# A change to a kernel

A Trainium2 kernel in raw Bass. Each change is traced through the code before it is run; then its result is given, and at the end why.

## The inputs

From the reference program:

~~~python
D_MODEL = 2048
BATCH = 1
SEQ = 256
DEPTH = 1
GDN_HEADS = 8
GDN_HEAD_DIM = 128
GDN_WIDTH = GDN_HEADS * GDN_HEAD_DIM
CONV_WIDTH = 4
GDN_CHUNK = 64
MOBA_HEADS = 8
MOBA_HEAD_DIM = 128
MOBA_WIDTH = MOBA_HEADS * MOBA_HEAD_DIM
MOBA_BLOCK = 256
MOBA_TOPK = 3
MOBA_QCHUNK = 128
NORM_EPS = 1e-6
NEG_INF = -1e30
SPLITS = (3 * GDN_WIDTH, GDN_WIDTH, GDN_HEADS, GDN_HEADS, 3 * MOBA_WIDTH, MOBA_WIDTH, D_MODEL, D_MODEL)
IN_WIDTH = 3 * GDN_WIDTH + GDN_WIDTH + 2 * GDN_HEADS + 3 * MOBA_WIDTH + MOBA_WIDTH + 2 * D_MODEL
D_MIX = D_MODEL
ROPE_THETA = 10000.0
RMS_EPS = 1e-6
NEG_INF_2 = -1e30
TINY = 1e-30
Q_BLOCK = 128
WIDTH_A = D_MIX // 2
HEAD_DIM_A = 128
N_HEADS_A = WIDTH_A // HEAD_DIM_A
N_KV_A = 2
GROUP_A = N_HEADS_A // N_KV_A
KV_A = N_KV_A * HEAD_DIM_A
CMP_BLOCK = 32
CMP_STRIDE = 16
CMP_HIDDEN = 256
SEL_BLOCK = 64
SEL_TOPK = 16
SEL_Q_CHUNK = 32
WIN_A = 512
FORCE_SCORE = 1e4
WIDTH_B = D_MIX - WIDTH_A
HEAD_DIM_B = 64
N_HEADS_B = WIDTH_B // HEAD_DIM_B
def setup_inputs(seed=0):
    out = dict(first_inputs(seed))
    for name, value in second_inputs(seed + 1).items():
        if name != "x":
            out[name + "_2"] = value
    return out
def setup_inputs(seed=0):
    import zlib
    import numpy as np
    out = dict(_drawn_inputs(seed))
    spreads = {}
    factors = {'cmp_k_w1_2': 3.62,
     'cmp_k_w2_2': 3.755,
     'cmp_k_pos_2': 8.0,
     'cmp_v_pos_2': 7.268,
     'sinks_2': 33.8,
     'norm_g_2': 8.0,
     'final_g_2': 32.793}
    for name, (base, spread) in spreads.items():
        noise = np.random.default_rng([zlib.crc32(name.encode()), seed]).standard_normal(out[name].shape)
        drawn = base * np.exp(spread * noise) if base else spread * noise
        out[name] = __import__('jax').numpy.asarray(drawn.astype(out[name].dtype))
    for name, factor in factors.items():
        out[name] = (out[name] * factor).astype(out[name].dtype)
    return out
~~~

## The kernel

This version passes the check below. Parts that the changes do not touch are left out, as marked.

~~~python
from contextlib import ExitStack
import numpy as np
import concourse.bass as bass
from concourse import mybir
F32 = mybir.dt.float32
F32R = mybir.dt.float32r
ALU = mybir.AluOpType
ACT = mybir.ActivationFunctionType
AXX = mybir.AxisListType.X
P = 128
SEQ = 256
NT = SEQ // P
D = 2048
KT = D // P
HEADS = 8
QUAD = 4
COLS = 512
PIECE_KT = 2
GDN_W = 1024
CONV = 4
# ... lines 21 to 26 left out
CMP_PAD = 32
CMP_RUN, CMP_EVERY = 2, 6
GATES = 24
GATE_RUNS = [(0, 3), (3, 3), (6, 3), (9, 3), (12, 2), (14, 2)]
PHASE = 512
CMP_L = 32
BLOCK = 32
# ... lines 34 to 41 left out
class Signal:
    def __init__(self, sem, name, known, step=1):
        self.sem, self.name, self.known, self.step, self.seen, self.n = sem, name, known, step, {}, 0
    def event(self, *key):
        self.n += self.step
        assert key not in self.seen, (self.name, key)
        self.seen[key] = self.n
        return self.sem, self.step
    def after(self, *key):
        if self.known is None:
            return self.sem, 1
        return self.sem, self.known[key]
class Group:
    def __init__(self, name, weight, col, lhs, kt=KT, cols=COLS, kind="proj", runs=None, pitch=None):
        self.name, self.weight, self.col, self.lhs, self.kt, self.cols, self.kind = name, weight, col, lhs, kt, cols, kind
        n = PIECE_KT * COLS // cols
        self.runs = runs or [(k, n) for k in range(0, kt, n)]
        self.pitch = pitch or cols
def groups():
# ... lines 61 to 64 left out
    def pairs(name, col):
        for s in range(2):
            out.append(Group(name + (s,), "w_in", col + s * SEQ, "h1", cols=SEQ, kind="pairs"))
    out.append(Group(("z", 0), "w_in", z, "h1"))
# ... lines 69 to 75 stand in the diff
    for h in range(2):
        for n, part in enumerate("qk"):
            pairs(("moba", part, h), mo + n * 1024 + h * COLS)
    for h in range(2):
        out.append(Group(("mz", h), "w_in", mz + h * COLS, "h1"))
    def gates(c):
        out.append(Group(("ga", c), "w_in", ga + c * COLS, "h1"))
# ... lines 83 to 110 left out
    for part in "kv":
        out.append(Group(("cmp", part), f"cmp_{part}_w1_2", 0, "blk", kt=CMP_L, cols=256, kind="cmp"))
    return out
GROUPS = groups()
PIECES = []
END = {}
# ... lines 117 to 128 left out
        END[GROUPS[_piece[0]].name] = _no
# ... lines 130 to 143 left out
def split_at(tick):
    if tick == 0 or tick >= TICKS or tick not in FULL or tick == FINAL - 2 or -3 <= tick - BORDER <= 4:
        return None
# ... lines 147 to 153 stand in the diff
        steps[tick].append(step)
    for n in range(3, KT // 2):
        at(n - 2, "x_flip", n)
    for n in range(4):
        at((4, 5, 6, 6)[n], "sq1", n)
    at(6, "small_rows")
    at(7, "norm1")
# ... lines 161 to 175 stand in the diff
                c = END[("conv", part, h, n)]
                at(c + 1, "raw_out", part, h, n)
                at(c + 2, "conv", part, h, n)
            at(c + 4, "conv_silu", part, h)
# ... lines 180 to 186 stand in the diff
        at(c + later + 1, "v_silu", h)
        at(c + later + 2 + h, "v_out", h)
    at(c + later + 1, "inv_zero")
    base = conv_end("v", 1) + 8
# ... lines 191 to 219 left out
        for part in "qk":
# ... lines 221 to 263 left out
    at(c + 2, "residual", 2, 1)
    at(c + 2, "h2_flip", 1, 1)
    at(c + 2, "h2_hi", 1, 1)
    at(c + 2, "h2_lo", 1, 1)
    at(c + 3, "y_rest")
    for t in range(NT):
# ... lines 270 to 286 stand in the diff
    at(c + 8, "rope_tables")
    def full(tick, n=0):
# ... lines 289 to 315 left out
    for n, part in enumerate("kv"):
# ... lines 317 to 336 left out
        tick.sort(key=lambda step: (step[0], step[-1]) not in (("att", 1), ("att", 2), ("catt", 2)))
    return steps
PLAN = plan()
def constants():
# ... lines 341 to 355 left out
    for d in (128, 64):
# ... lines 357 to 359 left out
        both = np.stack([np.concatenate([cos, cos], 1), np.concatenate([-sin, sin], 1)], 0).astype(f)
# ... lines 361 to 363 left out
def build(nc, known, ins, out):
    ctx = ExitStack()
    with ctx:
        signals = {}
        def signal(name, step=1):
# ... lines 369 to 373 left out
        ctx.enter_context(nc.sbuf_tensor("arena", [P, (end - start) // 4 - 16], F32))
# ... lines 375 to 386 left out
        h_hi, h_lo = h_both[:, 0], h_both[:, 1]
        ident = place("ident", [P, P], F32)
# ... lines 389 to 401 left out
        ones_r = place("ones_r", [P, P], F32R)
        r1_row = place("r1_row", [P, SEQ], F32)
# ... lines 404 to 411 left out
        r1, ry, r2, r3 = bit(NT), bit(NT), bit(NT), bit(NT)
        sum1, sumy, sum2, sum3 = bit(NT * 4), bit(NT * 4), bit(NT * 4), bit(NT * 4)
        tot = bit(NT)
        ba = bit(NT * 16)
        beta, g, gcum, ngcum, eg = (bit(NT * HEADS) for _ in range(5))
# ... lines 417 to 429 left out
        def arena(name, shape, dtype, kb):
            size = int(np.prod(shape[1:])) * 4
            assert R0 + kb * 1024 + size <= end, (name, kb, size, end - R0)
            return place(name, shape, dtype, R0 + int(kb * 1024))
# ... lines 434 to 453 left out
        v_late = [arena("v_raw", [P, NT, COLS], F32, 80)]
# ... lines 455 to 458 left out
        norm_rows = arena("norm_rows", [KT, P], F32, 64)
        norm_col = arena("norm_col", [P, KT], F32, 72)
        mzs = arena("mzs", [P, NT, HEADS, P], F32, 56)
        m_t = {"q": arena("mq_t", [P, HEADS, SEQ], F32, 64), "k": arena("mk_t", [P, HEADS, SEQ], F32, 72)}
        ob_hi = arena("ob_hi", [P, HEADS, SEQ], F32R, 64)
# ... lines 464 to 473 stand in the diff
        att_o = arena("att_o", [P, QUAD * P], F32, 104)
        sg = {"a": [arena(f"sga{i}", [P, NT, COLS], F32, 48 + 4 * i) for i in range(2)],
              "b": [arena(f"sgb{i}", [P, NT, COLS], F32, 88 + 4 * i) for i in range(2)]}
        merged = arena("merged", [P, NT, COLS], F32, 96)
        m_hi = arena("m_hi", [P, KT, SEQ], F32R, 16)
        m_lo = arena("m_lo", [P, KT, SEQ], F32R, 32)
# ... lines 480 to 482 left out
        norm2_col = arena("norm2_col", [P, KT], F32, 106)
# ... lines 484 to 510 left out
        acc = ctx.enter_context(nc.psum_tensor("acc", [P, 2, NT, COLS], F32))
        aux = ctx.enter_context(nc.psum_tensor("aux", [P, AUX, COLS], F32))
# ... lines 513 to 521 left out
        const_ready = signal("const_ready", 16)
# ... lines 523 to 532 left out
        used = signal("used")
        pe_did = signal("pe_did")
        act_did = signal("act_did")
        dve_did = signal("dve_did")
        pool_did = signal("pool_did")
# ... lines 538 to 557 left out
        def h2_flipped(k, t):
            n, m = k // 4, k // 2 % 2
            return aux[:, 2 * (n if n < 2 else t) + m, k % 2 * P:(k % 2 + 1) * P]
# ... lines 561 to 564 left out
        def acc_of(tick):
            return acc[:, PIECES[tick][0] % 2]
# ... lines 567 to 576 left out
        def corner(bank, rows, n, first=0):
# ... lines 578 to 602 left out
        def piece_source(no, col=None, cols=None):
            g, k0, n, _, _ = PIECES[no]
            group = GROUPS[g]
            w = ins[group.weight][0]
            col = group.col if col is None else col
            cols = group.cols if cols is None else cols
            return w[k0 * P:(k0 + n) * P, col:col + cols].rearrange("(k p) c -> p k c", p=P)
# ... lines 610 to 618 left out
        def whole(no):
            return GROUPS[PIECES[no][0]].kind == "cmp"
        @block.sync
        def _(sp):
            x = ins["x"][0].rearrange("(t p) d -> p t d", p=P)
            def load(no):
# ... lines 625 to 633 stand in the diff
                    return
                sp.dma_start(piece_view(raw_w[no % RAW_SLOTS], no), piece_source(no)).then_inc(
                    *raw_ready[no % RAW_SLOTS].event(no))
            sp.dma_start(ident[:], ins["ident"]).then_inc(*ident_ready.event(0))
            for no in range(KT // 2):
                cols = slice(2 * no * P, 2 * (no + 1) * P)
                sp.dma_start(x_in[:, :, cols], x[:, :, cols]).then_inc(*x_ready[no].event(0))
                if no == 0:
                    for k in range(PIECE_KT):
                        sp.dma_start(piece_view(raw_w[0], 0)[:, k], piece_source(0)[:, k]).then_inc(
# ... lines 644 to 646 left out
            loads = [
                (rows_in[0:96, 0], ins["conv_w"][0].rearrange("j (i c) -> (j i) c", c=P)),
                (rows_in[0:CMP_L, 1], ins["cmp_k_pos_2"][0]),
                (rows_in[CMP_L:2 * CMP_L, 1], ins["cmp_v_pos_2"][0]),
# ... lines 651 to 659 stand in the diff
            ]
            tables = [
                (below[:], ins["below"]),
                (masks[:], ins["masks"].rearrange("p (a b) -> p a b", a=2)),
                (cmask[:], ins["cmask"]),
                (fold[:, 0:2 * CMP_PAD], ins["fold"]),
# ... lines 666 to 687 left out
            for t in range(NT):
                for m in range(2):
                    cols = slice(m * COLS, (m + 1) * COLS)
# ... lines 691 to 695 left out
        def _(pool):
# ... lines 697 to 710 left out
            def norm1():
# ... lines 712 to 721 left out
            def k_scale(h):
# ... lines 723 to 729 left out
                pool.tensor_scalar(low, low, -1.0, None, ALU.mult).then_inc(*pool_did.event("k_scale", h))
            def blocks_away(h, t):
                pool.wait_ge(*dve_did.after("tri", h, t))
                for b in range(4):
# ... lines 734 to 740 stand in the diff
                        pool.wait_ge(*dve_did.after("v_tap", 0, 6))
                    pool.dma_start(v_late[j][j:P], v_late[0][0:P - j]).then_inc(*v_shifted[j].event(h, 0))
                    pool.dma_start(v_late[j][0:j, 1], v_late[0][P - j:P, 0]).then_inc(*v_shifted[j].event(h, 1))
            def inv_zero():
                pool.wait_ge(*dve_did.after("v_tap", 1, 6))
                link(pool.memset(inv_t[:], 0.0))
            def solve():
# ... lines 748 to 756 left out
                for j in range(BLOCK - 1):
                    rows, cols = j + 1, BLOCK - 1 - j
# ... lines 759 to 782 left out
            def branch(ab, c):
# ... lines 784 to 790 left out
            def y_last(t):
                pool.wait_ge(*dve_did.after("sumy", t))
                root(ry[:, t:t + 1], tot[:, t:t + 1], 1.0 / D, ("ry", t))
            def residual(n, t):
# ... lines 795 to 808 left out
            steps = {"token_out": token_out, "k_scale": k_scale, "delta_norm": delta_norm, "branch": branch, "blocks_away": blocks_away,
# ... lines 810 to 816 left out
        def _(act):
# ... lines 818 to 822 left out
            def split(no):
# ... lines 824 to 829 left out
            def scaled(dst, source, r, func, last):
                for t in range(NT):
                    i = act.activation(dst[:, t], source[:, t], func, scale=r[:, t:t + 1])
                i.then_inc(*last)
# ... lines 834 to 840 left out
            def flip(name, n, t):
# ... lines 842 to 849 left out
                act.activation(hi[:, quad(n), t * P:(t + 1) * P], source, ACT.Copy).then_inc(
                    *flip_hi.event(name, n, t))
            def x_hi(k):
                if k == 0:
                    act.wait_ge(*dve_did.after("norm_col"))
                act.wait_ge(*pe_did.after("x_flip", k))
                act.activation(x_split(h_hi, k), x_flipped(k), ACT.Copy, scale=norm_col[:, k:k + 1]).then_inc(
                    *act_did.event("x_hi", k))
            def x_flip(n):
                for k in range(2 * n, 2 * n + 2):
                    x_hi(k)
            def sq1(n):
                t = n % 2
                for m in range(n // 2 * 4, n // 2 * 4 + 4):
# ... lines 864 to 878 stand in the diff
                link(act.activation(tiles(sp1, HEADS), a3, ACT.Abs))
                link(act.activation(sp1, sp1, ACT.Exp, scale=-1.0))
                act.activation(sp1, sp1, ACT.Ln, bias=1.0).then_inc(*act_did.event("softplus"))
            def exp_gcum():
                act.wait_ge(*dve_did.after("gcum"))
                act.activation(eg, gcum, ACT.Exp)
                act.activation(tail, tail, ACT.Exp).then_inc(*act_did.event("eg"))
            def raw_out(part, h, s):
                c = END[("conv", part, h, s)]
                act.wait_ge(*used.after(c))
                if (part, h) == ("q", 0):
                    act.wait_ge(*act_did.after("sq1", 3))
                else:
                    act.wait_ge(*dve_did.after("conv", *before_qk(part, h), s))
                    act.wait_ge(*act_did.after("tap", *before_qk(part, h), s))
                act.activation(raw[:, 2 * s:2 * s + 2], pairs_of(c)[:, :, 1], ACT.Copy).then_inc(
                    *act_did.event("half", "conv", part, h, s))
            def m_out(part, h, s):
                c = END[("moba", part, h, s)]
                act.wait_ge(*used.after(c))
                if (part, h, s) == ("q", 0, 0):
                    act.wait_ge(*dve_did.after("v_tap", 1, 6))
                act.activation(m_t[part][:, two(h, s)], pairs_of(c)[:, :, 1], ACT.Copy).then_inc(
                    *act_did.event("half", "moba", part, h, s))
            def conv(part, h, n):
# ... lines 904 to 907 left out
                for i in range(2 * n, 2 * n + 2):
                    tap = act.activation(cv[:, i], raw[:, i], ACT.Copy,
                                         scale=conv_w[:, CONV - 1, first + i:first + i + 1])
                tap.then_inc(*act_did.event("tap", part, h, n))
# ... lines 912 to 923 stand in the diff
                act.activation(v, v, ACT.Silu).then_inc(*act_did.event("v_silu", h))
            def token_out(part, h):
# ... lines 926 to 930 left out
                if part == "k":
                    act.activation(k_tok[:, 0, quad(h)], aux[:, 2].rearrange("p (i c) -> p i c", c=P),
                                   ACT.Copy).then_inc(*act_did.event("k_tok", h))
# ... lines 934 to 958 left out
            def z_out(h):
# ... lines 960 to 963 left out
                for t in range(NT):
                    i = act.activation(zs[:, t, quad(h)], a[:, t].rearrange("p (i c) -> p i c", c=P), ACT.Silu,
                                       scale=r1[:, t:t + 1])
                i.then_inc(*act_did.event("z", h))
            def m_v_(h):
# ... lines 969 to 972 left out
                for t in range(NT):
                    i = act.activation(m_v[:, t, quad(h)], a[:, t].rearrange("p (i c) -> p i c", c=P), ACT.Copy,
                                       scale=r1[:, t:t + 1])
                i.then_inc(*act_did.event("m_v", h))
            def mz_out(h):
                a = acc_of(END[("mz", h)])
                act.wait_ge(*used.after(END[("mz", h)]))
                for t in range(NT):
                    i = act.activation(mzs[:, t, quad(h)], a[:, t].rearrange("p (i c) -> p i c", c=P), ACT.Silu,
                                       scale=r1[:, t:t + 1])
# ... lines 983 to 1003 left out
            def gate_out(ab, c):
                a = acc_of(END[("g" + ab, c)])
                act.wait_ge(*used.after(END[("g" + ab, c)]))
# ... lines 1007 to 1009 left out
            def y_out(c):
                a = acc_of(END[("wo", c)])
                act.wait_ge(*used.after(END[("wo", c)]))
                for t in range(NT):
                    if t:
                        act.wait_ge(*dve_did.after("y_out", c, t))
                    squares([(a[:, t], sumy[:, t * 4 + c:t * 4 + c + 1])], ("y_out", c, t))
            def y_last(t):
                if t == 0:
                    act.wait_ge(*pe_did.after("wo_half"))
# ... lines 1020 to 1032 stand in the diff
                cols = slice(n * COLS, (n + 1) * COLS)
                squares([(x2[:, t, cols], sum2[:, t * 4 + n:t * 4 + n + 1]) for t in range(NT)], ("sq2", n))
            def head_gates():
                act.wait_ge(*dve_did.after("rope_read", "kvb", NT - 1))
# ... lines 1037 to 1118 left out
            def tail_(t):
                cols = slice(3 * COLS, D)
# ... lines 1121 to 1125 left out
                act.activation(y, y, ACT.Copy, scale=r3[:, t:t + 1]).then_inc(*act_did.event("finish", t))
# ... lines 1127 to 1129 left out
            act.dma_start(norm_rows[:], ins["pre_norm_w"][0].rearrange("(k p) -> k p", p=P)).then_inc(*row_ready.event(0))
            act.wait_ge(*pool_did.after("ones"))
            act.activation(junk[:, 0:1], ones[:, 0:1], ACT.Copy).then_inc(*act_did.event("table"))
            act.wait_ge(*act_did.after("table"))
            def early_split(no, k):
                act.wait_ge(*(raw_half if (no, k) == (0, 0) else raw_ready[no]).after(0 if no == 0 else no))
                act.activation(piece_view(hi_w[no], no)[:, k], piece_view(raw_w[no], no)[:, k], ACT.Copy).then_inc(
# ... lines 1137 to 1139 left out
                early_split(0, k)
            for no in (1, 2):
# ... lines 1142 to 1148 stand in the diff
                     "m_v": m_v_, "mz_out": mz_out, "att": att, "flip": flip,
                     "gate_out": gate_out, "y_out": y_out, "head_gates": head_gates,
# ... lines 1151 to 1160 left out
        def _(dve):
# ... lines 1162 to 1166 left out
            def split(no):
                slot = slot_of(no)
                dve.wait_ge(*hi_ready.after(no))
                dve.tensor_tensor(piece_flat(lo_w[slot], no), piece_flat(raw_w[no % RAW_SLOTS], no),
                                  piece_flat(hi_w[slot], no).bitcast(F32), ALU.subtract).then_inc(*lo_ready.event(no))
            def flip(name, n, t):
# ... lines 1173 to 1181 left out
                    source = y_t[t][:]
                dve.wait_ge(*flip_hi.after(name, n, t))
# ... lines 1184 to 1196 stand in the diff
                dve.wait_ge(*act_did.after("softplus"))
                link(dve.tensor_scalar(beta, beta, 1.0, None, ALU.add))
# ... lines 1199 to 1206 left out
                dve.tensor_tensor(g_lo, g, g_hi[:].bitcast(F32), ALU.subtract).then_inc(*dve_did.event("g_parts"))
            def gcum_():
                dve.wait_ge(*pe_did.after("gcum"))
                link(dve.tensor_copy(gcum, aux[:, 1, 0:NT * HEADS]))
                dve.tensor_scalar(ngcum, gcum, -1.0, None, ALU.mult)
                dve.tensor_tensor(tail, aux[:, 1, NT * HEADS:NT * HEADS + HEADS], gcum[:, 0:HEADS],
                                  ALU.subtract).then_inc(*dve_did.event("gcum"))
            def x_lo(k):
                dve.wait_ge(*act_did.after("x_hi", k))
                dve.scalar_tensor_tensor(x_split(h_lo, k), x_flipped(k), norm_col[:, k:k + 1],
                                         x_split(h_hi, k).bitcast(F32), ALU.mult, ALU.subtract).then_inc(
                    *dve_did.event("x_lo", k))
            def x_flip(n):
                for k in range(2 * n, 2 * n + 2):
                    x_lo(k)
            def norm1():
                dve.wait_ge(*act_did.after("sq1", 3))
                dve.tensor_reduce(tot, tiles(sum1, 4), AXX, ALU.add).then_inc(*dve_did.event("sum1"))
            def small_rows():
                dve.wait_ge(*pe_did.after("small_rows"))
# ... lines 1227 to 1236 stand in the diff
                    last = dve.tensor_scalar(r1_diag[:, t], ident[:], r1[:, t:t + 1], None, ALU.mult)
                last.then_inc(*dve_did.event("r1_diag"))
            def r1_row_():
                dve.wait_ge(*pe_did.after("r1_row"))
                dve.tensor_copy(r1_row[:], aux[:, 2, 0:SEQ]).then_inc(*dve_did.event("r1_row"))
            def sum_pairs(to, name, key):
                c = END[name]
                dve.wait_ge(*act_did.after("half", *name))
                dve.tensor_tensor(to, to, pairs_of(c)[:, :, 0], ALU.add).then_inc(*dve_did.event(*key))
                dve.wait_ge(*dve_did.after(*key))
            def raw_out(part, h, s):
                to = raw[:, 2 * s:2 * s + 2]
                sum_pairs(to, ("conv", part, h, s), ("raw_sum", part, h, s))
                if (part, h, s) == ("q", 0, 0):
                    dve.wait_ge(*dve_did.after("r1_row"))
                dve.tensor_tensor(to, to, over_heads(r1_row[:], 2), ALU.mult).then_inc(
                    *dve_did.event("raw_out", part, h, s))
            def m_out(part, h, s):
                to = m_t[part][:, two(h, s)]
                sum_pairs(to, ("moba", part, h, s), ("m_sum", part, h, s))
                key = ("m_out", part, h) if s else ("m_half", part, h)
                dve.tensor_tensor(to, to, over_heads(r1_row[:], 2), ALU.mult).then_inc(*dve_did.event(*key))
            def conv(part, h, n):
# ... lines 1260 to 1268 left out
                last.then_inc(*dve_did.event("conv", part, h, n))
            def v_tap(h, n):
                v = v_tok[:, :, quad(h)].rearrange("p t i c -> p t (i c)")
# ... lines 1272 to 1278 stand in the diff
                    dve.wait_ge(*v_shifted[j].after(h, 1))
                    last = dve.tensor_tensor(v_late[j][:], v_late[j][:], row, ALU.mult)
                else:
                    dve.wait_ge(*dve_did.after("v_tap", h, n - 1))
                    last = dve.tensor_tensor(v, v, v_late[j][:], ALU.add)
                last.then_inc(*dve_did.event("v_tap", h, n))
            def v_out(h):
                dve.wait_ge(*act_did.after("v_silu", h))
                dve.wait_ge(*pool_did.after("k_scale", h))
# ... lines 1288 to 1453 left out
            def branch(ab, c):
# ... lines 1455 to 1467 left out
            def y_out(c):
# ... lines 1469 to 1471 left out
                cols = slice(c * COLS, (c + 1) * COLS)
# ... lines 1473 to 1477 left out
            def y_project(t):
                cols = slice(3 * COLS, D)
                dve.tensor_tensor(y1[:, t, cols], acc_of(BORDER)[:, t], post_row[:, cols], ALU.mult).then_inc(
                    *dve_did.event("y_out", 3, t))
            def y_last(t):
                dve.wait_ge(*act_did.after("y_out", 3, t))
# ... lines 1484 to 1487 left out
            def y_rest():
                y_project(1)
            def residual(n, t):
                dve.wait_ge(*pool_did.after("ry", t))
                dve.wait_ge(*dve_did.after("y_out", n, t if n == 3 else 0))
# ... lines 1493 to 1505 stand in the diff
                dve.wait_ge(*dve_did.after("norm2_col"))
            def norm2():
                dve.wait_ge(*act_did.after("sq2", 3))
# ... lines 1509 to 1515 left out
            def rope(*name):
# ... lines 1517 to 1519 left out
                dve.wait_ge(*used.after(END[name]))
# ... lines 1521 to 1551 left out
            def catt(n):
                s = cs[:].rearrange("p (i c) -> p i c", c=CMP_PAD)
                if n == 1:
                    dve.wait_ge(*pe_did.after("catt", 1))
                    both = cs[:].rearrange("p (i c) -> p i c", c=NT * CMP_PAD)
# ... lines 1557 to 1560 left out
                if n == 2:
                    dve.wait_ge(*act_did.after("cexp"))
                    both = cs[:].rearrange("p (i c) -> p i c", c=NT * CMP_PAD)
# ... lines 1564 to 1597 left out
            def y2_out(c):
# ... lines 1599 to 1602 left out
                cols = slice(c * COLS, (c + 1) * COLS)
# ... lines 1604 to 1607 left out
            def tail_(t):
                cols = slice(3 * COLS, D)
# ... lines 1610 to 1627 left out
            dve.tensor_copy(norm_col[:], aux[:, 3, 0:KT]).then_inc(*dve_did.event("norm_col"))
            dve.wait_ge(*dve_did.after("norm_col"))
            def early_split(no, k):
                dve.wait_ge(*hi_ready.after(no, k))
                dve.tensor_tensor(piece_view(lo_w[no], no)[:, k], piece_view(raw_w[no], no)[:, k],
                                  piece_view(hi_w[no], no)[:, k].bitcast(F32), ALU.subtract).then_inc(
                    *(lo_ready.event(no) if k else dve_did.event("lo_half", no)))
            for k in range(PIECE_KT):
                x_lo(k)
                early_split(0, k)
            for no in (1, 2):
# ... lines 1639 to 1652 stand in the diff
                if split_at(tick) is not None:
                    split(split_at(tick))
                for name, *args in PLAN[tick]:
                    if name in steps:
                        steps[name](*args)
        @block.tensor
        def _(pe):
            held = {b: () for b in range(AUX)}
            def take(b, *readers):
                for s, *key in held[b]:
                    pe.wait_ge(*s.after(*key))
                held[b] = readers
            def turn(to, source):
                return pe.transpose(to, source, ident[0:source.shape[0], 0:source.shape[0]])
            acc_readers = {}
            for c in range(4):
# ... lines 1669 to 1672 left out
                acc_readers[("wo", c)] = (((act_did, "y_out", c, 1), (dve_did, "y_out", c, 0)) if c < 3 else
                                          (dve_did, "y_out", c, 1))
                acc_readers[("w2", c)] = (dve_did, "x3", c)
            for h in range(2):
                acc_readers[("moba", "v", h)] = (act_did, "m_v", h)
                for s in range(2):
                    for part in "qk":
# ... lines 1680 to 1692 stand in the diff
            def wait_readers(name):
                r = acc_readers[name]
                for s, *key in (r if isinstance(r[0], tuple) else (r,)):
                    pe.wait_ge(*s.after(*key))
            filled = set()
            def h2_split(k, t):
                if ("h2", k, t) not in filled:
                    filled.add(("h2", k, t))
                    pe.wait_ge(*dve_did.after("h2_lo", k, t))
            def half_products(no, t):
                g_, k0, n, first, last = PIECES[no]
                group = GROUPS[g_]
                if first and t == 0:
                    wait_readers(GROUPS[g_ - 2].name)
# ... lines 1707 to 1726 left out
            def products(no):
# ... lines 1728 to 1760 left out
                if group.kind == "pairs":
                    for c in range(2):
                        for k in range(n):
                            cols, x = slice(c * P, (c + 1) * P), h_both[:, :, k0 + k]
# ... lines 1765 to 1797 left out
            def h2_flip(n, t):
# ... lines 1799 to 1803 left out
                last.then_inc(*pe_did.event("h2_flip", n, t))
            def norm2_col_():
                take(0, (dve_did, "norm2_col"))
                pe.wait_ge(*norm2_ready.after(0))
                turn(aux[:, 0, 0:KT], norm2_rows[:]).then_inc(*pe_did.event("norm2_col"))
            def x_flip(n):
                pe.wait_ge(*x_ready[n].after(0))
                for k in range(2 * n, 2 * n + 2):
                    take(k % AUX, (dve_did, "x_lo", k))
# ... lines 1813 to 1839 stand in the diff
                pe.wait_ge(*pool_did.after("ones"))
                pe.matmul(aux[:, 1, 0:NT * HEADS], upto[:], g, start=True, stop=True)
                pe.matmul(aux[:, 1, NT * HEADS:NT * HEADS + HEADS], ones[:], g[:, 0:HEADS], start=True,
                          stop=True).then_inc(*pe_did.event("gcum"))
            def conv_back(part, h):
                reader = {"q": (act_did, "sq", "q", h), "k": (act_did, "k_tok", h)}
# ... lines 1846 to 2030 left out
            def catt(n):
# ... lines 2032 to 2051 left out
                elif n == 4:
# ... lines 2053 to 2055 left out
                    for i in range(QUAD):
                        for g_ in range(2):
                            for t in range(NT):
                                rows = cmp_tile(g_, t)
# ... lines 2060 to 2064 left out
            def r1_row_():
# ... lines 2066 to 2070 left out
            def small_rows():
# ... lines 2072 to 2079 left out
            def early_products(no):
# ... lines 2081 to 2095 left out
                i.then_inc(*used.event(no))
                if no == 0:
                    x_flip(2)
            pe.wait_ge(*pool_did.after("ones"))
            warm(6)
            pe.wait_ge(*ident_ready.after(0))
            take(3, (dve_did, "norm_col"))
            pe.wait_ge(*row_ready.after(0))
# ... lines 2104 to 2110 stand in the diff
                     "att": att, "flip": flip, "rope_flip": rope_flip,
                     "cmp_fold": cmp_fold, "cmp_out": cmp_out, "catt": catt}
            for tick in range(TICKS + LAST):
# ... lines 2114 to 2130 left out
def kernel(**inputs):
# ... lines 2132 to 2136 left out
    for _ in range(2):
        nc = _bacc.Bacc("TRN2", target_bir_lowering=False, num_devices=1)
        ins = {n: nc.dram_tensor(f"in_{n}", a.shape, mybir.dt.from_np(a.dtype), kind="ExternalInput").ap()
# ... lines 2140 to 2144 left out
~~~

## The check

Each version is built for the chip and then run in the instruction-level simulator with its race detector on. The run must end, and the outputs must be finite and agree with the reference within bounds. A version can fail by a data race, a semaphore race, a deadlock, NaN or inf, wrong values, a read of memory that it has not written, or a refusal by the build. The simulator fills memory that was never written with NaN and refuses most reads of bytes that still belong to an earlier tile.

## Change 1, to the kernel above

~~~diff
--- before.py
+++ after.py
@@ -69,7 +69,11 @@
     for h in range(2):
         for n, part in enumerate("qk"):
             pairs(("conv", part, h), n * GDN_W + h * COLS)
-        out.append(Group(("conv", "v", h), "w_in", 2 * GDN_W + h * COLS, "h1"))
+        if h == 0:
+            out.append(Group(("conv", "v", 0, 0), "w_in", 2 * GDN_W, "h1", cols=256 + 16, runs=GATE_RUNS, pitch=320))
+            out.append(Group(("conv", "v", 0, 1), "w_in", 2 * GDN_W + 256, "h1", cols=256))
+        else:
+            out.append(Group(("conv", "v", h), "w_in", 2 * GDN_W + h * COLS, "h1"))
     out.append(Group(("z", 1), "w_in", z + COLS, "h1"))
     for h in range(2):
         out.append(Group(("moba", "v", h), "w_in", mo + 2 * 1024 + h * COLS, "h1"))
@@ -147,7 +151,7 @@
     no = FULL[FULL.index(tick) + AHEAD]
     return no if no < TICKS else None
 def conv_end(part, h):
-    return END[("conv", part, h) if part == "v" else ("conv", part, h, 1)]
+    return END[("conv", part, h) if (part, h) == ("v", 1) else ("conv", part, h, 1)]
 def plan():
     steps = [[] for _ in range(TICKS + LAST)]
     def at(tick, *step):
@@ -161,15 +165,11 @@
     at(8, "r1_diag")
     at(10, "r1_row")
     at(10, "z_out", 0)
-    at(18, "ba_split")
-    at(20, "few_rows", "ba")
-    at(21, "ba")
-    at(22, "softplus")
-    at(23, "gates")
-    at(24, "gcum")
-    at(25, "exp_gcum")
+    at(18, "ones_r")
+    for n, step in enumerate(("ba", "softplus", "gates", "gcum", "exp_gcum")):
+        at(END[("conv", "v", 0, 0)] + 1 + n, step)
     for h in range(2):
-        at(conv_end("k", h) + 8, "k_scale", h)
+        at(conv_end("k", h) + (13, 8)[h], "k_scale", h)
     for h in range(2):
         for part in "qk":
             for n in range(2):
@@ -180,7 +180,9 @@
             at(c + 5, "conv_back", part, h)
             at(c + 7, "token_out", part, h)
         c = conv_end("v", h)
-        at(c + 1, "v_raw", h)
+        if h == 0:
+            at(END[("conv", "v", 0, 0)] + 1, "v_raw", 0, 0)
+        at(c + 1, "v_raw", h, 1)
         at(c + 1, "v_shift", h)
         for n, later in enumerate(V_TICKS[h]):
             at(c + later, "v_tap", h, n)
@@ -270,17 +272,14 @@
         at(c + 3, "h2_flip", 2, t)
     at(c + 3, "split", c + 5)
     at(c + 3, "sq2", 0)
-    for t in range(NT):
-        at(c + 4, "h2_hi", 2, t)
-        at(c + 4, "h2_lo", 2, t)
+    at(c + 4, "h2_rows", 2)
     for t in range(NT):
         at(c + 4, "residual", 3, t)
     at(c + 4, "split", c + 6)
     at(c + 5, "sq2", 1)
     for t in range(NT):
         at(c + 5, "h2_flip", 3, t)
-        at(c + 6, "h2_hi", 3, t)
-        at(c + 6, "h2_lo", 3, t)
+    at(c + 6, "h2_rows", 3)
     at(c + 6, "sq2", 2)
     at(c + 6, "sq2", 3)
     at(c + 7, "norm2")
@@ -464,10 +463,7 @@
         ob_lo = arena("ob_lo", [P, HEADS, SEQ], F32R, 72)
         m_v = arena("m_v", [P, NT, HEADS, P], F32, 80)
         zs = arena("zs", [P, NT, HEADS, P], F32, 88)
-        ba_raw = arena("ba_raw", [P, KT, 16], F32, 96)
-        ba_parts = arena("ba_parts", [P, KT, 2, 16], F32R, 97.5)
         r1_diag = arena("r1_diag", [P, NT, P], F32, 101)
-        few_t = arena("few_t", [32, SEQ], F32, 101)
         junk = arena("junk", [P, COLS], F32, 104)
         att_s = arena("att_s", [P, QUAD * SEQ], F32, 96)
         att_p = arena("att_p", [P, NT, QUAD * P], F32, 100)
@@ -625,9 +621,11 @@
                 if no >= RAW_SLOTS:
                     old = no - RAW_SLOTS
                     sp.wait_ge(*(used if whole(old) else lo_ready).after(old))
-                if GROUPS[PIECES[no][0]].name == ("kvb",):
+                name = GROUPS[PIECES[no][0]].name
+                if name in (("kvb",), ("conv", "v", 0, 0)):
                     to = piece_view(raw_w[no % RAW_SLOTS], no)
-                    sp.dma_start(to[:, :, 256:256 + GATES], piece_source(no, 3584, GATES)).then_inc(
+                    col, cols = (3584, GATES) if name == ("kvb",) else (4 * GDN_W, 16)
+                    sp.dma_start(to[:, :, 256:256 + cols], piece_source(no, col, cols)).then_inc(
                         *raw_ready[no % RAW_SLOTS].event("gates", no))
                     sp.dma_start(to[:, :, 0:256], piece_source(no, None, 256)).then_inc(
                         *raw_ready[no % RAW_SLOTS].event(no))
@@ -651,9 +649,7 @@
             ]
             for n, (to, source) in enumerate(loads):
                 sp.dma_start(to, source).then_inc(*rows_ready.event(n))
-            ba_cols = ins["w_in"][0][:, 4 * GDN_W:4 * GDN_W + 16].rearrange("(k p) c -> p k c", p=P)
-            narrow = [(ba_raw[:, k:k + 4], ba_cols[:, k:k + 4]) for k in range(0, KT, 4)]
-            narrow += [
+            narrow = [
                 (dt_row, ins["dt_bias"][0].partition_broadcast(P)),
                 (alog_row, ins["a_log"][0].partition_broadcast(P)),
                 (upto[:], ins["upto"]),
@@ -734,7 +730,7 @@
                     pool.dma_start(block_scratch[0][b, t, quad(h)].rearrange("i r c -> r i c"),
                                    diagonal_block(chain[t]["wide"], b)).then_inc(*blocks_out[h][t].event(b))
             def v_shift(h):
-                pool.wait_ge(*act_did.after("v_raw", h))
+                pool.wait_ge(*act_did.after("v_raw", h, 1))
                 pool.wait_ge(*pool_did.after("v_zero", CONV - 1))
                 for j in range(1, CONV):
                     if h:
@@ -864,15 +860,11 @@
                     act.wait_ge(*x_ready[m].after(0))
                 squares([(x_in[:, t, c * COLS:(c + 1) * COLS], sum1[:, t * 4 + c:t * 4 + c + 1])
                          for c in range(n // 2 * 2, n // 2 * 2 + 2)], ("sq1", n))
-            def ba_split():
-                act.wait_ge(*const_ready.after(6))
-                act.activation(ba_parts[:, :, 0], ba_raw[:], ACT.Copy).then_inc(*act_did.event("ba_hi"))
+            def ones_r_():
                 act.activation(ones_r[:], ones[:], ACT.Copy).then_inc(*act_did.event("ones_r"))
-            def few_rows(key):
-                act.wait_ge(*pe_did.after("few_rows", key))
-                act.activation(few_t[:], aux[0:32, 0, 0:SEQ], ACT.Copy).then_inc(*act_did.event("few_rows", key))
             def softplus():
                 act.wait_ge(*dve_did.after("ba"))
+                act.wait_ge(*const_ready.after(2))
                 b3, a3 = tiles(ba, 16)[:, :, 0:HEADS], tiles(sp0, HEADS)
                 act.activation(tiles(beta, HEADS), b3, ACT.Exp, scale=-1.0)
                 act.activation(nexp, alog_row, ACT.Exp)
@@ -912,12 +904,16 @@
             def conv_silu(part, h):
                 act.wait_ge(*dve_did.after("conv", part, h, 1))
                 act.activation(silu_of(part, h), cv[:], ACT.Silu).then_inc(*act_did.event("silu", part, h))
-            def v_raw(h):
-                c = END[("conv", "v", h)]
+            def v_raw(h, s):
+                if h:
+                    c, cols, width = END[("conv", "v", 1)], slice(0, COLS), COLS
+                    act.wait_ge(*dve_did.after("v_tap", 0, 6))
+                else:
+                    c, cols, width = END[("conv", "v", 0, s)], slice(256 * s, 256 * (s + 1)), 256
                 act.wait_ge(*used.after(c))
-                if h:
-                    act.wait_ge(*dve_did.after("v_tap", 0, 6))
-                scaled(v_late[0], acc_of(c), r1, ACT.Copy, act_did.event("v_raw", h))
+                if (h, s) == (0, 0):
+                    act.wait_ge(*dve_did.after("ba"))
+                scaled(v_late[0][:, :, cols], acc_of(c)[:, :, 0:width], r1, ACT.Copy, act_did.event("v_raw", h, s))
             def v_silu(h):
                 act.wait_ge(*dve_did.after("v_tap", h, 6))
                 v = v_tok[:, :, quad(h)]
@@ -1020,13 +1016,20 @@
                 else:
                     act.wait_ge(*used.after(BORDER - 2))
                 squares([(acc_of(BORDER)[:, t], sumy[:, t * 4 + 3:t * 4 + 4])], ("y_out", 3, t))
+            def h2_hi_pair(k, t):
+                for k in (k, k + 1):
+                    last = act.activation(h_hi[:, k, t * P:(t + 1) * P], h2_flipped(k, t), ACT.Copy,
+                                          scale=norm2_col[:, k:k + 1])
+                last.then_inc(*act_did.event("h2_hi", k, t))
             def h2_hi(n, t):
                 act.wait_ge(*pe_did.after("h2_flip", n, t))
-                for k in range(4 * n, 4 * n + 4):
-                    last = act.activation(h_hi[:, k, t * P:(t + 1) * P], h2_flipped(k, t), ACT.Copy,
-                                          scale=norm2_col[:, k:k + 1])
-                    if k % 2:
-                        last.then_inc(*act_did.event("h2_hi", k, t))
+                for k in (4 * n, 4 * n + 2):
+                    h2_hi_pair(k, t)
+            def h2_rows(n):
+                for k in (4 * n, 4 * n + 2):
+                    for t in range(NT):
+                        act.wait_ge(*pe_did.after("h2_flip", n, t))
+                        h2_hi_pair(k, t)
             def sq2(n):
                 for t in range(NT):
                     act.wait_ge(*dve_did.after("x2", n, t))
@@ -1142,7 +1145,7 @@
                 x_flip(no)
                 for k in range(PIECE_KT):
                     early_split(no, k)
-            steps = {"x_flip": x_flip, "sq1": sq1, "few_rows": few_rows, "ba_split": ba_split, "softplus": softplus, "exp_gcum": exp_gcum, "sq2": sq2, "split": split, "y_last": y_last, "h2_hi": h2_hi,
+            steps = {"x_flip": x_flip, "sq1": sq1, "ones_r": ones_r_, "softplus": softplus, "exp_gcum": exp_gcum, "sq2": sq2, "split": split, "y_last": y_last, "h2_hi": h2_hi, "h2_rows": h2_rows,
                      "raw_out": raw_out, "m_out": m_out, "conv": conv, "conv_silu": conv_silu, "v_raw": v_raw, "v_silu": v_silu,
                      "token_out": token_out, "decay": decay, "tri_flip": tri_flip,
                      "delta": delta, "delta_norm": delta_norm, "z_out": z_out,
@@ -1184,13 +1187,14 @@
                 dve.tensor_tensor(lo[at], source, hi[at].bitcast(F32), ALU.subtract).then_inc(
                     *flip_lo.event(name, n, t))
             def ba_():
-                dve.wait_ge(*pe_did.after("ba"))
+                c = END[("conv", "v", 0, 0)]
+                dve.wait_ge(*used.after(c))
                 dve.wait_ge(*pool_did.after("r1"))
                 for t in range(NT):
-                    last = dve.tensor_scalar(ba[:, t * 16:(t + 1) * 16], aux[:, 0, t * 16:(t + 1) * 16], r1[:, t:t + 1],
+                    last = dve.tensor_scalar(ba[:, t * 16:(t + 1) * 16], acc_of(c)[:, t, 256:256 + 16], r1[:, t:t + 1],
                                              None, ALU.mult)
                 link(last)
-                dve.wait_ge(*const_ready.after(6))
+                dve.wait_ge(*const_ready.after(2))
                 dve.tensor_tensor(tiles(sp0, HEADS), tiles(ba, 16)[:, :, HEADS:2 * HEADS], over_heads(dt_row, NT),
                                   ALU.add).then_inc(*dve_did.event("ba"))
             def gates():
@@ -1227,10 +1231,6 @@
                 dve.tensor_copy(conv_w[:].rearrange("p j i -> p (j i)"), aux[:, 0, 0:CONV * 24])
                 dve.tensor_copy(pos["k"][:], aux[:, 1, 0:CMP_L])
                 dve.tensor_copy(pos["v"][:], aux[:, 1, CMP_L:2 * CMP_L]).then_inc(*dve_did.event("small_rows"))
-            def ba_split():
-                dve.wait_ge(*act_did.after("ba_hi"))
-                dve.tensor_tensor(ba_parts[:, :, 1], ba_raw[:], ba_parts[:, :, 0].bitcast(F32),
-                                  ALU.subtract).then_inc(*dve_did.event("ba_lo"))
             def r1_diag_():
                 dve.wait_ge(*pool_did.after("r1"))
                 for t in range(NT):
@@ -1272,7 +1272,7 @@
                 j = (0, 3, 3, 1, 1, 2, 2)[n]
                 row = over_heads(v_rows[:, h, CONV - 1 - j], NT)
                 if n == 0:
-                    dve.wait_ge(*act_did.after("v_raw", h))
+                    dve.wait_ge(*act_did.after("v_raw", h, 1))
                     dve.wait_ge(*v_rows_ready[h].after(CONV - 1))
                     last = dve.tensor_tensor(v, v_late[0][:], row, ALU.mult)
                 elif n % 2:
@@ -1493,13 +1493,19 @@
                 cols = slice(n * COLS, (n + 1) * COLS)
                 dve.scalar_tensor_tensor(x2[:, t, cols], y1[:, t, cols], ry[:, t:t + 1], x2[:, t, cols],
                                          ALU.mult, ALU.add).then_inc(*dve_did.event("x2", n, t))
-            def h2_lo(n, t):
-                for k in range(4 * n, 4 * n + 4):
+            def h2_lo_pair(k, t):
+                dve.wait_ge(*act_did.after("h2_hi", k + 1, t))
+                for k in (k, k + 1):
                     at = (slice(None), k, slice(t * P, (t + 1) * P))
-                    if k % 2 == 0:
-                        dve.wait_ge(*act_did.after("h2_hi", k + 1, t))
                     dve.scalar_tensor_tensor(h_lo[at], h2_flipped(k, t), norm2_col[:, k:k + 1], h_hi[at].bitcast(F32),
                                              ALU.mult, ALU.subtract).then_inc(*dve_did.event("h2_lo", k, t))
+            def h2_lo(n, t):
+                for k in (4 * n, 4 * n + 2):
+                    h2_lo_pair(k, t)
+            def h2_rows(n):
+                for k in (4 * n, 4 * n + 2):
+                    for t in range(NT):
+                        h2_lo_pair(k, t)
             def norm2_col_():
                 dve.wait_ge(*pe_did.after("norm2_col"))
                 dve.tensor_copy(norm2_col[:], aux[:, 0, 0:KT]).then_inc(*dve_did.event("norm2_col"))
@@ -1639,14 +1645,14 @@
                 x_flip(no)
                 for k in range(PIECE_KT):
                     early_split(no, k)
-            steps = {"x_flip": x_flip, "norm1": norm1, "r1_diag": r1_diag_, "small_rows": small_rows, "ba_split": ba_split,
+            steps = {"x_flip": x_flip, "norm1": norm1, "r1_diag": r1_diag_, "small_rows": small_rows,
                      "norm2": norm2, "ba": ba_, "gates": gates,
                      "gcum": gcum_, "r1_row": r1_row_, "raw_out": raw_out, "m_out": m_out, "conv": conv,
                      "token_out": token_out, "v_tap": v_tap, "v_out": v_out, "gu": gu,
                      "tri": tri, "lift": lift, "pair_y": pair_y, "pair_t": pair_t,
                      "join_y": join_y, "join_t": join_t,
                      "delta": delta, "delta_norm": delta_norm, "delta_gate": delta_gate, "z_norm": z_norm, "att": att, "flip": flip,
-                     "branch": branch, "y_out": y_out, "y_last": y_last, "y_rest": y_rest, "residual": residual, "h2_lo": h2_lo, "split": split,
+                     "branch": branch, "y_out": y_out, "y_last": y_last, "y_rest": y_rest, "residual": residual, "h2_lo": h2_lo, "h2_rows": h2_rows, "split": split,
                      "norm2_col": norm2_col_, "rope_tables": rope_tables, "rope": rope,
                      "blocks": blocks, "catt": catt, "y_gate": y_gate, "y2_out": y2_out, "tail": tail_}
             for tick in range(TICKS + LAST):
@@ -1680,13 +1686,15 @@
                         acc_readers[("conv", part, h, s)] = (dve_did, "raw_sum", part, h, s)
                     for part in "qk":
                         acc_readers[("moba", part, h, s)] = (dve_did, "m_sum", part, h, s)
-                acc_readers[("conv", "v", h)] = (act_did, "v_raw", h)
                 acc_readers[("z", h)] = (act_did, "z", h)
                 acc_readers[("mz", h)] = (act_did, "mz", h)
                 acc_readers[("za", h)] = (act_did, "z2", h)
                 acc_readers[("zb", h)] = (act_did, "z2", 2 + h)
                 for name in ("qa", "qb"):
                     acc_readers[(name, h)] = (dve_did, "rope_read", name, h, NT - 1)
+            acc_readers[("conv", "v", 0, 0)] = (act_did, "v_raw", 0, 0), (dve_did, "ba")
+            acc_readers[("conv", "v", 0, 1)] = (act_did, "v_raw", 0, 1)
+            acc_readers[("conv", "v", 1)] = (act_did, "v_raw", 1, 1)
             for name in ("kcv", "ksv", "kwv", "kvb"):
                 acc_readers[(name,)] = ((dve_did, "rope_read", name, NT - 1), (act_did, "values", name))
             acc_readers[("kvb",)] += ((act_did, "head_gates"),)
@@ -1813,27 +1821,6 @@
                     for t in range(NT):
                         last = turn(x_flipped(k)[:, t], x_in[:, t, k * P:(k + 1) * P])
                     last.then_inc(*pe_did.event("x_flip", k))
-            def few_rows(key):
-                n, w = 16, ba_parts
-                take(0, (act_did, "few_rows", key))
-                pe.wait_ge(*dve_did.after(key + "_lo"))
-                for k in range(KT):
-                    both = (2 * n, w[:, k].rearrange("p b c -> p (b c)"), h_hi), (n, w[:, k, 0], h_lo)
-                    for m, (rows, w_k, x) in enumerate(both if k < KT - 1 else both[::-1]):
-                        i = pe.matmul(aux[0:rows, 0, 0:SEQ], w_k, x[:, k], start=k == 0 and m == 0,
-                                      stop=k == KT - 1 and m == 1)
-                i.then_inc(*pe_did.event("few_rows", key))
-            def few_columns(key, reader):
-                n = 16
-                take(0, (reader, key))
-                pe.wait_ge(*act_did.after("few_rows", key))
-                for t in range(NT):
-                    for b in range(2):
-                        i = pe.matmul(aux[:, 0, t * n:(t + 1) * n], few_t[0:2 * n, t * P:(t + 1) * P],
-                                      ident[0:2 * n, b * n:(b + 1) * n], start=b == 0, stop=b == 1)
-                i.then_inc(*pe_did.event(key))
-            def ba_():
-                few_columns("ba", dve_did)
             def gcum_():
                 take(1, (dve_did, "gcum"))
                 pe.wait_ge(*dve_did.after("g"))
@@ -2104,7 +2091,7 @@
             turn(aux[:, 3, 0:KT], norm_rows[:]).then_inc(*pe_did.event("norm_col"))
             x_flip(0)
             warm(2)
-            steps = {"small_rows": small_rows, "few_rows": few_rows, "ba": ba_, "gcum": gcum_, "r1_row": r1_row_, "x_flip": x_flip,
+            steps = {"small_rows": small_rows, "gcum": gcum_, "r1_row": r1_row_, "x_flip": x_flip,
                      "conv_back": conv_back, "h2_flip": h2_flip, "norm2_col": norm2_col_,
                      "gram": gram, "tri_flip": tri_flip, "pair_y": pair_y, "pair_t": pair_t,
                      "join_y": join_y, "join_t": join_t, "delta": delta,
~~~

### Trace

**Step 1, the hunks in order.**
- Groups: ("conv","v",0) becomes ("conv","v",0,0) (272 columns, GATE_RUNS, pitch 320) and ("conv","v",0,1) (256 columns).
- `conv_end`: v head 0 now ends at ("conv","v",0,1).
- Plan: the ba steps become five steps after END[v,0,0]; `ones_r` at 18; `k_scale` 0 moves from +8 to +13.
- Plan: `v_raw` gains an s index; `h2_rows` replaces the (n,t) steps for n = 2, 3.
- Arena: `ba_raw`, `ba_parts`, `few_t` go.
- SP: gate columns are loaded by a second DMA; `narrow` loses four entries.
- Pool `v_shift` and DVE `v_tap` wait on ("v_raw",h,1).
- ACT: `ones_r_`, `softplus` wait, `v_raw`, h2 pairs. DVE: `ba_` reads acc, h2 pairs.
- PE: acc readers renamed; `few_rows`, `few_columns` and `ba_` removed.

**Step 2, piece sizes.** A slot holds PIECE_KT * COLS = 1024 floats per partition. GATE_RUNS (0,3),(3,3),(6,3),(9,3),(12,2),(14,2) covers k = 0..15; 3 × 320 = 960 floats fits. The second group gets n = 1024 // 256 = 4, so (0,4),(4,4),(8,4),(12,4). Ten pieces replace eight. Output widths of 272 and 256 fit one 512-float bank.

**Step 3, are the 16 columns right and complete?** For piece (0,3): `to[:, :, 256:256 + cols]` with (4096, 16), then columns 0:256 from 2048. SPLITS puts 3072 + 1024 = 4096 before the two 8-wide fields, so 4096:4112 is both of them, as the removed `ba_cols` read. Both DMAs add 16 to one semaphore; `event(no)` comes second, so its wait value includes both full increments. An intermediate count cannot satisfy it.

**Step 4, is the gap 272..319 read unwritten?** `piece_flat` feeds DVE `split`, and its definition is left out. If it spans the pitch, the bytes come from an earlier occupant of the slot. The first z group supplies 8 pieces and four conv pair groups supply 4 each, 24 pieces of the full 1024 floats, before v(0,0). Slots of 4 KiB could not number 24 beside the rest of the printed arena with its offsets past 100 KiB. Old bytes are therefore finite, and no product names these columns.

**Step 5, acc parity and readers.** Let c = END[("conv","k",0,1)]. Then v(0,0) ends at c+6 and v(0,1) at c+10. The parity comes from `PIECES[tick][0] % 2`, so a new group shifts all uniformly. The group two after v(0,0) is ("conv","q",1,0). Its readers are `(act_did, "v_raw", 0, 0), (dve_did, "ba")`, a tuple of tuples, which `wait_readers` handles. v(0,1) and v(1) have single readers ("v_raw",0,1) and ("v_raw",1,1). Every one of these events is issued: (0,0) at c+7, (0,1) at c+11, (1,1) one tick after its end.

**Step 6, do ACT and DVE meet in one bank?** At c+7 DVE reads `acc_of(c)[:, t, 256:256 + 16]` while ACT's `v_raw(0,0)` reads columns 0:256 of the same banks. The Trainium skill's PSUM page makes that a collision even for reads at disjoint columns. ACT has `act.wait_ge(*dve_did.after("ba"))` before `scaled`, and "ba" is incremented by the sp0 add, after `link(last)`. DVE is finished with the bank. v(0,1) is written by PE in the other parity.

**Step 7, does that wait make a cycle?** In tick c+7 `ba` is appended before `token_out` and `v_raw`. DVE `ba` needs used(c+6), r1 and const_ready. DVE's own `split` precedes its steps and waits on ACT's hi. ACT's loop order is left out. In the passing code ACT's `y_out` waits on `dve_did.after("y_out", c, t)`, so ACT steps already depend on DVE steps around them. The printed lines give no cycle. Then softplus c+8, gates c+9, gcum c+10, exp_gcum c+11 run forward.

**Step 8, constants.** `narrow` is now dt_row 0, alog_row 1, upto 2; its list closes right after upto. The old index 6 was 4 + 2, so after(2) is the same entry, assuming the left-out loop still enumerates. `softplus` reads alog_row and has its own new wait. PE `gcum` reads upto after waiting on "g", which descends from "ba" and its const_ready wait. `ones_r_` reads `ones`, awaited by ACT in its preamble.

**Step 9, removed blocks.** `take(0, ...)` in the few_* steps goes; `held[0]` then keeps the small_rows reader, which the next `take(0)` will await. `pe_did "ba"`, "few_rows" and "ba_lo" have no printed waiter left. gcum's `take(1)` at c+10 comes after `small_rows` at 6, the last earlier step to take bank 1, so the reader held there is already scheduled.

**Step 10, k_scale.** For h = 0 it moves to c+13, after exp_gcum at c+11. Its waits are in left-out lines. `v_out(0)` waits on it and sits at c+10+later+2. Pool now issues `v_shift(0)` at c+11 first; that needs v_raw(0,1), made at c+11 from used(c+10). No wait points backward. For h = 1 nothing moves.

**Step 11, v buffers.** `v_raw(0,0)` writes columns 0:256 and (0,1) writes 256:512 of v_late[0]. Both go out on ACT in order and increment act_did, so waiting for ("v_raw",0,1) covers both. For h = 1 the wait on v_tap(0,6) keeps the buffer from being overwritten; that tap follows the earlier shifts and taps.

**Step 12, h2 pairs.** In `for k in (k, k + 1)` the tuple is built once: k = 8 gives 8, 9, and the event key is ("h2_hi", 9, t). `h2_lo_pair(8,t)` waits on exactly that. For n = 2 the order is (8,0) bank 0, (8,1) bank 2, (10,0) bank 1, (10,1) bank 3. ACT leaves a bank before DVE enters it, and the next ACT bank differs. For n = 3 the same order repeats with keys 13, 13, 15, 15. Could PE refill a bank early? Its `take` lines are left out, but lo(11,t) is still issued after lo(9,t), and `h2_split` waits on each (k,t). Both flips of c+3 and c+5 precede the c+4 and c+6 rows.

**Step 13, forecast.** No fault emerges from the printed lines. The riskiest new access is the two-engine read of the v(0,0) banks, closed by ACT's wait on "ba" and PE's pair of readers. Remaining doubt lies in left-out users of old names and in the split order on ACT. A pass is the likelier result.

Verdict before the run: it passes the check (chance of passing: 85 in 100).

### Result

The version passed the check. It also gave the right result on a Trainium2 chip.

## Why change 1 passed

A near version failed with a data race:

~~~text
PsumBankConflict: PSUM bank conflict (core 0): DVE READ(acc) and the earlier Activation READ(acc) both use PSUM bank 2, partitions 0-31, and nothing orders them: the earlier instruction is Activation instruction #83 and engine DVE is only synchronized with Activation instructions through #80.
Prior Instruction I-1524 : ACT Activation wait:S[used]>=30 out=[dt.float32@v_raw_113_set:[[1024, 128], [1, 256]]] in=[dt.float32@acc_set+1024:[[2048, 128], [1, 256]], 0, dt.float32@small_74_set+32:[[560, 128], [1, 1]], 0] func=ActivationFunctionType.Copy 
[cut]
~~~

From that version to this one:

~~~diff
--- before.py
+++ after.py
@@ -912,4 +912,6 @@
                     c, cols, width = END[("conv", "v", 0, s)], slice(256 * s, 256 * (s + 1)), 256
                 act.wait_ge(*used.after(c))
+                if (h, s) == (0, 0):
+                    act.wait_ge(*dve_did.after("ba"))
                 scaled(v_late[0][:, :, cols], acc_of(c)[:, :, 0:width], r1, ACT.Copy, act_did.event("v_raw", h, s))
             def v_silu(h):
~~~

The place most easily broken is the finished ("conv", "v", 0, 0) group, whose PSUM banks two engines read in the same tick. DVE's `ba_` takes `acc_of(c)[:, t, 256:256 + 16]` and ACT's `v_raw(0, 0)` takes `acc_of(c)[:, :, 0:width]`. In the near version both wait on `used` for the same piece, and the further wait of `ba_` on Pool's "r1" does not order DVE against ACT.

The Trainium skill's PSUM page says that two engines on one bank and quadrant collide, reads against reads and disjoint columns included.

The near version lacks only `act.wait_ge(*dve_did.after("ba"))`, and its message names this place. The ACT read waits for `used` at 30, which is 8 + 16 + 6 pieces. It starts at float 1024 of `acc`, bank 2, and is 256 wide. DVE knows ACT only through #80, and the read is #83. The DVE instruction is cut from the message; the scaling in `ba_` is the only printed DVE read of this group, and a wait on "ba" could not order a DVE read issued after that signal.

With the wait, ACT starts only after the `sp0` add that signals "ba", which comes after `link(last)`. DVE's wait list in `ba_` holds nothing that ACT makes later in that step, so no cycle shows there. PE refills the banks only after both `(act_did, "v_raw", 0, 0), (dve_did, "ba")`.

The trace in hindsight. Step 6 decided it: it asked whether ACT and DVE meet in one bank and closed the question with the same line that the near version lacks. 

Recounted: 24 pieces precede the group, its six make 30, and the message shows that 30.

Step 4 (number of raw slots, columns that products read), step 7 (ACT's loop order), step 8 (the enumerating loop), step 9 (readers held on bank 1), step 10 (the waits of `k_scale`) and step 12 (PE's `take` in `h2_flip`) rested on left-out lines or inference. The simulator pass settles these for this build there: no deadlock, no unwritten read, no reported race. The separate chip run gave the right result.

To carry over. When a change packs two results into one matmul group so that different engines evacuate them, check that a wait orders the two readers of the shared PSUM bank even though their columns are disjoint, and that the refill waits for both.
